# A change to a kernel

A Trainium2 kernel in raw Bass. Each change is traced through the code before it is run; then its result is given, and at the end why.

## The inputs

From the reference program:

~~~python
D_MODEL = 1024
BATCH = 1
SEQ = 512
DEPTH = 2
HEAD_DIM = 64
N_HEADS_A = 8
N_HEADS_B = 8
WIDTH_A = N_HEADS_A * HEAD_DIM
WIDTH_B = N_HEADS_B * HEAD_DIM
DILATED_CONFIGS = ((128, 1), (512, 4), (2048, 16))
SEG = 128
Q_BLOCK = 128
RET_HEADS = 4
RET_QK_DIM = D_MODEL // RET_HEADS
RET_V_DIM = 2 * D_MODEL // RET_HEADS
RET_CHUNK = 128
MLP_HIDDEN = 4 * D_MODEL
RMS_EPS = 1e-6
GN_EPS = 1e-6
EVEN_IN = 3 * WIDTH_A + 3 * WIDTH_B + N_HEADS_B
ODD_IN = 6 * D_MODEL
N_EVEN = (DEPTH + 1) // 2
N_ODD = DEPTH // 2
kernel_name = "hybrid_dilated_fox_retention_trunk"
_drawn_inputs = setup_inputs
def setup_inputs(seed: int = 0) -> dict:
    key = jax.random.key(seed)
    ks = jax.random.split(key, 12)
    f32 = jnp.float32
    out_scale = (2.0 * DEPTH) ** -0.5
    def dense(k, shape, fan_in, scale=1.0):
        return jax.random.normal(k, shape, f32) * (scale * fan_in ** -0.5)
    return {
        "x": jax.random.normal(ks[0], (BATCH, SEQ, D_MODEL), f32),
        "norm_mix_g": 1.0 + 0.02 * jax.random.normal(ks[1], (DEPTH, D_MODEL), f32),
        "norm_ffn_g": 1.0 + 0.02 * jax.random.normal(ks[2], (DEPTH, D_MODEL), f32),
        "even_w_in": dense(ks[3], (N_EVEN, D_MODEL, EVEN_IN), D_MODEL),
        "even_b_f": 2.0 + 0.5 * jax.random.normal(ks[4], (N_EVEN, N_HEADS_B), f32),
        "even_w_out": dense(ks[5], (N_EVEN, WIDTH_A + WIDTH_B, D_MODEL), WIDTH_A + WIDTH_B, out_scale),
        "odd_w_in": dense(ks[6], (N_ODD, D_MODEL, ODD_IN), D_MODEL),
        "odd_w_out": dense(ks[7], (N_ODD, 2 * D_MODEL, D_MODEL), 2 * D_MODEL, out_scale),
        "ffn_w_in": dense(ks[8], (DEPTH, D_MODEL, MLP_HIDDEN), D_MODEL),
        "ffn_w_out": dense(ks[9], (DEPTH, MLP_HIDDEN, D_MODEL), MLP_HIDDEN, out_scale),
        "final_g": 1.0 + 0.02 * jax.random.normal(ks[10], (D_MODEL,), f32),
    }
def setup_inputs(seed=0):
    import zlib
    import numpy as np
    out = dict(_drawn_inputs(seed))
    spreads = {}
    factors = {'norm_mix_g': 3.677, 'norm_ffn_g': 3.289, 'final_g': 2.927}
    for name, (base, spread) in spreads.items():
        noise = np.random.default_rng([zlib.crc32(name.encode()), seed]).standard_normal(out[name].shape)
        drawn = base * np.exp(spread * noise) if base else spread * noise
        out[name] = jnp.asarray(drawn.astype(out[name].dtype))
    for name, factor in factors.items():
        out[name] = (out[name] * factor).astype(out[name].dtype)
    return out
~~~

## The kernel

This version passes the check below. Parts that the changes do not touch are left out, as marked.

~~~python
from contextlib import ExitStack
import numpy as np
import concourse.bass as bass
from concourse import mybir
F32 = mybir.dt.float32
F32R = mybir.dt.float32r
BF16 = mybir.dt.bfloat16
ALU = mybir.AluOpType
ACT = mybir.ActivationFunctionType
P = 128
S = 512
D = 1024
TT = S // P
KT = D // P
HD = 64
# ... lines 16 to 20 left out
CHUNKS = HID // D
# ... lines 22 to 25 left out
PAN_O = 8
PAN_END = PAN_O + 4 * RH
JOB_O = 4 * PAN_O + 1
JOB_END = JOB_O + 20 * RH
AEV_O = 24
LEV_O = 16
DEV_O = 9
DEV_END = DEV_O + 8 * RH
A11, A12, S1, S4, S2, S3, A22 = ("A11", "A12", "S1", "S4", "S2", "S3", "A22")
B11, B21, T1, B22, T2, T3, T4 = ("B11", "B21", "T1", "B22", "T2", "T3", "T4")
# ... lines 36 to 48 stand in the diff
PAIRS = ((0, 1), (2, 3), (0, 2), (1, 3))
MLP_END_ORDER = (2, 3, 0, 1)
# ... lines 51 to 54 left out
    if norm in (0, 2):
# ... lines 56 to 63 left out
def use_done(use, t=1):
# ... lines 65 to 67 left out
def added(g, i, t=1):
    return 14 * g + 2 * i + t + 1
# ... lines 70 to 77 stand in the diff
GATE_JOB = 4
GATE_COLS = 32 + NFOX
# ... lines 80 to 113 left out
OFF = {3: 0, 2: 512, 1: 896, 0: 1152}
# ... lines 115 to 119 left out
def out_order(at, q):
    return (q % 2, q // 2) if isinstance(at, int) else (q // 4, q % 4)
def trunk(nc, x_in, norm_mix_g, norm_ffn_g, even_w_in, even_b_f, even_w_out, odd_w_in, odd_w_out,
# ... lines 123 to 131 left out
    with ExitStack() as ctx:
        def sb(name, shape, dt=F32):
            return ctx.enter_context(nc.sbuf_tensor(name, shape, dt))
        def sem(name):
            return ctx.enter_context(nc.semaphore(name))
# ... lines 137 to 140 left out
        x = sb("x", [P, TT, D])
# ... lines 142 to 148 left out
        x_q = nc.alloc_sbuf_tensor_at("x_q", [P, TT * D], F32R, offset=x_at)
# ... lines 150 to 197 left out
        LOW, HIGH = slice(0, 256), slice(256, 512)
        H_BLOCK = {A11: 0, A12: 1, A22: 3, S1: 4, S4: 5, S2: 6, S3: 7}
        def a_blocks(stage):
            first, second = hf[:, 0:4], hf[:, 4:8]
# ... lines 202 to 210 left out
        def panel_part(s, a, k):
            return w_slots[PAIRS[s][k // 4]][:, a, k % 4, :]
# ... lines 213 to 216 left out
        def residual_part(i, t):
            rows, cols = PRODUCTS[i][4]
            return x[:, 2 * rows + t, 512 * cols:512 * cols + 512]
        def hidden_part(j, b, tokens):
            return hf[:, 4 * j + 2 * b:4 * j + 2 * b + 2, tokens]
        def pair_of(first, b):
            return bank[first + b][:, :].rearrange("p (k n) -> p k n", k=2)
# ... lines 224 to 226 left out
        y_sb = arena[:, 6656:8704].rearrange("p (t n) -> p t n", t=TT)
# ... lines 228 to 232 left out
        bank = [ctx.enter_context(nc.psum_tensor(f"bank{i}", [P, 512], F32)) for i in range(8)]
# ... lines 234 to 236 left out
        job_done = sem("job_done")
        aev = sem("aev")
        lev = sem("lev")
        dev = sem("dev")
        x_landed = [sem(f"x_landed{t}") for t in range(TT)]
# ... lines 242 to 286 left out
        t_made = {v: [sem(f"t_made_{v}_{half}") for half in range(2)] for v in (T1, T2, T3, T4)}
        h_copied = sem("h_copied")
# ... lines 289 to 295 stand in the diff
        s_made = sem("s_made")
        a_hi = sem("a_hi")
# ... lines 298 to 317 left out
        def _(sp):
            def load_x(t):
                sp.dma_start(x[:, t, :], x_tiles[t]).then_inc(x_landed[t], 16)
            def quarter(n, c, srcs):
                if isinstance(n, int) and n == PAN_O:
# ... lines 323 to 331 left out
                elif not (isinstance(n, int) and n == 0):
                    sp.wait_ge(lo_split, 4 * n + c - 3)
                for e, src in enumerate(srcs):
                    dst = raw[:, c, e, :]
                    if len(src.shape) == 3:
                        dst = dst.rearrange("p (w n) -> p w n", w=2)
                    sp.dma_start(dst, src).then_inc(raw_landed[c], 16)
# ... lines 339 to 346 left out
            def e_panel(n):
# ... lines 348 to 350 left out
                if kind == "qk":
# ... lines 352 to 355 left out
            first = e_panel(0)
            quarter(0, 0, first[0:2])
            quarter(0, 1, first[2:4])
            load_x(1)
            for c in range(2, 4):
                quarter(0, c, first[2 * c:2 * c + 2])
            load_x(2)
            load_x(3)
            with nc.allow_non_contiguous_dma(reason="eight biases, one a partition"):
                for dst, src in ((causal, c_causal), (delta, c_delta), (lncount, c_lncount),
                                 (bias_f[:, :], even_b_f.rearrange("a f -> f a"))):
                    sp.dma_start(dst, src).then_inc(const_landed, 16)
# ... lines 368 to 372 left out
            for t in range(TT):
                load_x(t)
            def block_in(stage, name, k, n):
                layer, c = stage // (2 * CHUNKS), stage // 2 % CHUNKS
                tile = 2 if name == "B12" else raw_tile(stage, name)
                for half in range(2):
                    if stage % (2 * CHUNKS) == 0:
                        if tile < 2:
                            sp.wait_ge(lo_split, 4 * ((PAN_O, PAN_END)[layer] - 1) + 2 * tile + half + 1)
                        else:
                            sp.wait_ge(job_done, (JOB_O - 4, JOB_END - 8)[layer])
# ... lines 384 to 398 left out
                    src = w[r0 + 256 * half:r0 + 256 * half + 256, c0:c0 + 512].rearrange("(k p) n -> p k n", p=P)
                    dst = raws[tile][:, 1024 * half:1024 * half + 1024].rearrange("p (k n) -> p k n", k=2)
                    sp.dma_start(dst, src).then_inc(m_landed[2 * tile + half], 16)
# ... lines 402 to 425 left out
            for t in range(TT - 1):
                sp.wait_ge(xn_ready, 16 + t + 1)
                sp.dma_start(out_tiles[token_tile(4, t)], xn_end[:, t % 2, :]).then_inc(out_saved[t % 2], 16)
            for f in range(2):
                half = slice(512 * f, 512 * f + 512)
                sp.wait_ge(xn_ready, 16 + TT + f)
                sp.dma_start(out_tiles[token_tile(4, TT - 1)][:, half], xn_end[:, 1, half]).then_inc(out_saved[1], 16)
# ... lines 433 to 435 left out
        def _(pe):
            def job(parity, stat, mov, slot_waits, kts=KT, first=None):
                for k in range(kts):
                    slot_waits(k)
                    for n, (a, b) in enumerate(PASSES):
                        mm = pe.matmul(bank[parity][:, :] if first is None else bank[parity][0:first, :],
                                       stat(k, a), mov(k, b),
                                       start=(k == 0 and n == 0), stop=(k == kts - 1 and n == 2))
                mm.then_inc(job_done, 1)
# ... lines 445 to 451 left out
            def turn_xn(norm, t):
                pe.wait_ge(xn_ready, 4 * norm + t + 1)
                for b in range(2):
                    if t >= 2:
                        if norm in (1, 3):
                            pe.wait_ge(h_copied, 8 * (norm // 2) + 2 * (t - 2) + b + 1)
                        else:
                            pe.wait_ge(hT_lo, ht_count(norm, t - 2, b))
                    dst = bank[4 + 2 * (t % 2) + b]
                    for k in range(4):
                        mm = pe.transpose(dst[:, P * k:P * k + P],
                                          xn_of(norm)[:, t % 2, P * (4 * b + k):P * (4 * b + k) + P], ident[:, :])
                    mm.then_inc(xnT_done, 1)
            def first_panel():
                for turn, half in enumerate((1, 0)):
                    pe.wait_ge(hT_lo, HT_BASE[2] + 4 * turn + 4)
                    for q in range(4):
                        if turn == 0 and q in (1, 2):
                            turn_xn(2, 1 + q)
                        if turn == 0 and q >= 2:
                            pe.wait_ge(p_added, added(CHUNKS - 1, 6, q - 2))
                        c = 256 * half
                        for k in range(KT):
# ... lines 475 to 481 stand in the diff
                            mm.then_inc(job_done, 1)
            def first_stage(g, i):
# ... lines 484 to 491 stand in the diff
                    else:
# ... lines 493 to 498 stand in the diff
                            pe.wait_ge(dev, 5 if layer == 0 else DEV_END)
# ... lines 500 to 504 left out
                    elif i == 2:
                        if g % CHUNKS:
                            pe.wait_ge(p_added, added(g - 1, 3, b))
# ... lines 508 to 516 stand in the diff
                        for k in range(4):
                            if b == 0 and m == 0 and k % 2 == 0:
                                pe.wait_ge(m_lo, 2 * use + k // 2 + 1)
                            for n, (p, q) in enumerate(PASSES):
                                c = P * (2 * b + m)
                                mm = pe.matmul(bank[first + b][:, 256 * m:256 * m + 256],
# ... lines 523 to 525 left out
                    mm.then_inc(p_done, 1)
            def second_stage(g, i, t):
                first, starts, (dg, before), _, _, _ = PRODUCTS[i]
                use = 14 * g + 7 + i
# ... lines 530 to 536 stand in the diff
                    pe.wait_ge(h_copied, 8 * (g // CHUNKS) + 8)
                if t == 0:
                    pe.wait_ge(a_lo, 7 * g + i + 1)
                for k in range(4):
                    if t == 0 and k % 2 == 0:
                        pe.wait_ge(m_lo, 2 * use + k // 2 + 1)
                    for n, (a, b) in enumerate(PASSES):
                        mm = pe.matmul(bank[first + t][:, :], a_ring[a_slot(g, i)][:, a, k, P * t:P * t + P],
                                       w_slots[use_slot(use)][:, b, k, :],
                                       start=(starts and k == 0 and n == 0), stop=(k == 3 and n == 2), skip_group_check=True)
# ... lines 547 to 555 stand in the diff
                        if g == CHUNKS - 1 and i == 6:
                            if t == 0:
                                pe.wait_ge(p_added, added(g, 3))
                            turn_xn(2, t)
# ... lines 560 to 566 left out
            def scores_unit(h, u):
# ... lines 568 to 571 left out
                if u == 0:
                    pe.wait_ge(lev, e_lev(e_job_of(h // 2, 1)))
# ... lines 574 to 581 left out
                for tb in UNITS[u]:
                    n = P * (tb + 1)
                    tokens = slice(P * tb, P * tb + P)
                    pe.matmul(dst[:, col:col + n], q_stack[:, st, head, tokens], k_stack[:, st, head, 0:n],
                              start=True, stop=False)
                    mm = pe.matmul(dst[:, col:col + n], q_stack[:, st, head, tokens], k_lo[:, st, head, 0:n],
                                   start=False, stop=not fox)
                    if fox:
                        mm = pe.matmul(dst[:, col + n - P:col + n], ident_bf[:, :], causal_bf[:, :],
                                       start=False, stop=True)
                    col += n
                mm.then_inc(score_done, 1)
# ... lines 594 to 596 left out
            def turn_prob(h, u):
# ... lines 598 to 603 left out
                for tb in UNITS[u]:
                    for s in range(tb + 1):
                        mm = pe.transpose(dst[:, col:col + P], prob[:, h % 2, OFF[tb] + P * s:OFF[tb] + P * s + P],
                                          ident[:, :])
                        col += P
                mm.then_inc(ptT_done, 1)
            def gather_values(h):
# ... lines 611 to 613 left out
                for u in range(3):
                    pt_wait(h, u)
                    for tb in UNITS[u]:
                        for s in range(tb + 1):
                            c = P * tb + HD * (h % 2)
                            o = OFF[tb] + P * s
                            mm = pe.matmul(bank[6][:, c:c + HD], probT[:, o:o + P],
                                           v_sb[:, s, HD * (h % 8):HD * (h % 8) + HD],
                                           start=(s == 0), stop=(s == tb))
                mm.then_inc(pv_done, 1)
            def turn_output(pair):
# ... lines 625 to 627 left out
                for t in range(TT):
                    mm = pe.transpose(bank[7][:, P * t:P * t + P], o_sb[:, P * t:P * t + P], ident[:, :])
                mm.then_inc(oT_done, 1)
            def out_part(j, ks):
                n = 6 + (j - e_first_job(6)) // 4
                w, t = (n + 1) % 2, (j - e_first_job(6)) % 4
                for k in ks:
# ... lines 635 to 638 left out
                    for i, (a, b) in enumerate(PASSES):
                        mm = pe.matmul(bank[out_bank(j)][:, :], oT[a][:, k, P * t:P * t + P], panel_part(w, b, k),
                                       start=(k == 0 and i == 0), stop=(k == KT - 1 and i == 2))
                if ks[-1] == KT - 1:
                    mm.then_inc(job_done, 1)
            def e_job_free(j):
# ... lines 645 to 651 left out
                elif p < 25:
                    pe.wait_ge(lev, e_lev(p))
                else:
                    pe.wait_ge(dev, 1 + p - 24)
            def value_part(q, c):
                pe.wait_ge(lo_split, c + 1)
                pe.wait_ge(hT_lo, 2 * q + 1 + c // 2)
                for k in (2 * c, 2 * c + 1):
                    for i, (a, b) in enumerate(PASSES):
                        mm = pe.matmul(bank[e_bank(q)][:, :], hT[a][:, k, P * q:P * q + P], panel_part(1, b, k),
                                       start=(k == 0 and i == 0), stop=(k == KT - 1 and i == 2))
                if c == 3:
                    mm.then_inc(job_done, 1)
# ... lines 665 to 676 left out
            def project(j, k, stat, mov):
                if k == 0:
                    e_job_free(j)
                for i, (a, b) in enumerate(PASSES):
                    mm = pe.matmul(bank[e_bank(j)][:, :], stat(k, a), mov(k, b), start=(k == 0 and i == 0),
                                   stop=(k == KT - 1 and i == 2))
                if k == KT - 1:
                    mm.then_inc(job_done, 1)
            pe.wait_ge(wf_lo, 1)
            e_job_free(GATE_JOB)
            for k in range(KT):
                mm = pe.matmul(bank[GATE_JOB % 2][0:GATE_COLS, :], wf_stack[:, k, :], hT[0][:, k, :],
# ... lines 689 to 693 left out
            mm.then_inc(job_done, 1)
            def k_tile(j, k):
# ... lines 696 to 706 left out
                if E_PANELS[n][0] == "v":
                    project(j, k, lambda k, a: hT[a][:, k, P * q:P * q + P], lambda k, b: panel_part(w, b, k))
                else:
                    c = 256 * (q % 2) + P * (q // 2)
                    project(j, k, lambda k, a: panel_part(w, a, k)[:, c:c + P], lambda k, b: hT[b][:, k, :])
# ... lines 712 to 740 left out
            for j in range(29, 33):
                e_job_free(j)
                out_part(j, range(KT))
                if j in (30, 31):
                    turn_xn(1, j - 30)
            for g in range(CHUNKS):
                mlp(g)
            def r_free(h, stage, q):
                if stage == "qk":
                    if q < 2:
                        pe.wait_ge(aev, AEV_O + 12 * h - 1 + q)
                        pe.wait_ge(dev, DEV_O + 8 * (h - 2) + 7 + q)
# ... lines 753 to 759 stand in the diff
                    else:
                        pe.wait_ge(aev, AEV_O + 12 * h + 7 + q)
                elif q >= 2:
                    pe.wait_ge(dev, DEV_O + 8 * (h - 1) + q - 1)
                elif isinstance(h, int) and h == RH:
# ... lines 765 to 767 left out
            def r_qk(h, n, s):
                for q in range(4):
                    r_free(h, "qk", q)
                    job((JOB_O + q) % 2, lambda k, a: panel_part(s, a, k)[:, P * q:P * q + P], lambda k, b: hT[b][:, k, :],
                        quarter_wait(n) if q == 0 else nowait)
            def r_vg(h, n, s, stage):
                for q in range(4):
                    r_free(h, stage, q)
                    job((JOB_O + q) % 2, lambda k, a: hT[a][:, k, P * q:P * q + P], lambda k, b: panel_part(s, b, k),
                        quarter_wait(n) if q == 0 else nowait)
            def r_scores(h):
                for s in range(4):
                    if s == 0:
                        pe.wait_ge(lev, LEV_O + 8 * h + 4)
# ... lines 782 to 784 left out
                    for k in range(2):
                        for i, (a, b) in enumerate(PASSES):
                            mm = pe.matmul(bank[2 + s % 2][:, 0:n], rq_parts[:, a, 1, k, P * s:P * s + P],
                                           rq_parts[:, b, 0, k, S - n:S],
                                           start=(k == 0 and i == 0), stop=(k == 1 and i == 2))
                    mm.then_inc(rs_done, 1)
            def r_values(h):
                pe.wait_ge(lev, LEV_O + 8 * h + 8)
                for t in range(4):
                    pe.wait_ge(att_ready, 4 * h + t + 1)
                    if not (isinstance(h, int) and h == 0):
                        pe.wait_ge(yT_lo, 4 * h - 3 + t)
                    for s in range(t + 1):
                        o = ATT_OFF[s] + P * (t - s)
                        for i, (a, b) in enumerate(PASSES):
                            mm = pe.matmul(bank[4 + t][:, :], att_parts[:, a, o:o + P], rv_parts[b][:, s, :],
                                           start=(s == 0 and i == 0), stop=(s == t and i == 2))
                    mm.then_inc(ro_done, 1)
            def r_turn(h):
                for k in range(4):
                    for t in range(4):
                        if k == 0:
                            pe.wait_ge(y_ready, 4 * h + t + 1)
                        mm = pe.transpose(bank[4 + k][:, P * t:P * t + P], y_sb[:, t, P * k:P * k + P], ident[:, :])
                    mm.then_inc(yT_done, 1)
            def r_out(h, n, s, at):
                for q in range(8):
# ... lines 812 to 817 left out
                    job((JOB_O + q) % 2, lambda k, a: yT[a][:, k, P * t:P * t + P],
                        lambda k, b: panel_part(s, b, 2 * k + f), waits, kts=4)
                    if isinstance(at, int) and q in (4, 6):
                        turn_xn(3, (q - 4) // 2)
# ... lines 822 to 839 left out
        def _(act):
            def split(n, c, slot, first_job=None):
# ... lines 842 to 844 left out
                nc.scalar.activation(panel_quarter(slot, 0, c), raw[:, c], ACT.Copy).then_inc(hi_split, 1)
            def square_sum(norm, t):
# ... lines 847 to 860 left out
                if norm == 4 and t == TT - 1:
# ... lines 862 to 865 left out
            def half_sum():
                act.wait_ge(p_added, added(2 * CHUNKS - 1, 5))
                act.wait_ge(ss_ready, 16 + TT - 2)
                act.wait_ge(var_ready, 17)
                nc.scalar.activation(junk_end[:, 512:D], x[:, token_tile(4, TT - 1), 512:D], ACT.Square,
                                     accum_out=ssum[:, 0:1]).then_inc(half_square, 1)
            def hT_parts(norm, t):
                for b in range(2):
                    act.wait_ge(xnT_done, 8 * norm + 2 * t + b + 1)
                    c = P * token_tile(norm, t)
                    nc.scalar.activation(hT[0][:, 4 * b:4 * b + 4, c:c + P],
                                         bank[4 + 2 * (t % 2) + b][:, :].rearrange("p (k n) -> p k n", k=4),
                                         ACT.Copy).then_inc(hT_hi, 1)
            def h_parts(norm, t):
                for b in range(2):
                    act.wait_ge(xnT_done, 8 * norm + 2 * t + b + 1)
                    src = bank[4 + 2 * (t % 2) + b][:, :].rearrange("p (k n) -> p k n", k=4)
                    if t < 2 or b == 1:
                        block, c = (b if t < 2 else H_BLOCK[A22]), P * (t % 2)
                        nc.scalar.activation(h_ops[:, block, 0, :, c:c + P], src, ACT.Copy).then_inc(hT_hi, 1)
                    nc.scalar.activation(hf[:, 4 * b:4 * b + 4, P * t:P * t + P], src, ACT.Copy).then_inc(h_copied, 1)
            def h_sum_hi(layer, op):
                act.wait_ge(s_made, sums_of(layer) + (S1, S2, S4, S3).index(op) + 1)
                nc.scalar.activation(h_ops[:, H_BLOCK[op], 0], a_source(0, op), ACT.Copy).then_inc(hs_hi, 1)
            def w_hi(stage, i, half):
                use, value = 7 * stage + i, VALUES[stage % 2][i]
                layer = use // LAYER_USES
                if use % LAYER_USES < W_SLOTS:
                    act.wait_ge(job_done, (JOB_O, JOB_END)[layer] - (4, 8)[layer] * (i == 0))
                else:
                    act.wait_ge(p_done, use_done(use - W_SLOTS))
                tile = raw_tile(stage, value)
                if value in t_made:
                    act.wait_ge(t_made[value][half], 16 * stage + 16)
                else:
                    act.wait_ge(m_landed[2 * tile + half], 16 * stage + 16)
                nc.scalar.activation(w_flat(use_slot(use), 0, half), raws[tile][:, 1024 * half:1024 * half + 1024],
                                     ACT.Copy).then_inc(m_hi, 1)
            def w_hi_both(stage, i):
                w_hi(stage, i, 0)
                w_hi(stage, i, 1)
            def part_copy(g, n, b):
                act.wait_ge(p_done, use_done(14 * g + (0, 2, 3)[n], b))
                if g % CHUNKS:
                    act.wait_ge(a_lo, 7 * g)
                elif n == 0:
# ... lines 912 to 919 stand in the diff
                nc.scalar.activation(block, block, ACT.Relu).then_inc(m_relu, 1)
            def relu_last(g, b):
# ... lines 922 to 928 stand in the diff
                    act.wait_ge(m_relu, 3 * g + n + 1)
                else:
                    act.wait_ge(last_relu, 2 * g + 2)
                nc.scalar.activation(block, block, ACT.Square).then_inc(m_square, 1)
            def operand_hi(g, i):
# ... lines 934 to 942 left out
                nc.scalar.activation(a_ring[a_slot(g, i)][:, 0], a_source(1, op), ACT.Copy).then_inc(a_hi, 1)
            def mlp(g):
# ... lines 945 to 968 stand in the diff
                w_hi_both(stage, 6)
                w_hi_both(stage + 1, 0)
                relu(g, 1)
                square(g, 1)
                relu(g, 2)
                square(g, 2)
                operand_hi(g, 0)
                operand_hi(g, 1)
                w_hi(stage + 1, 1, 0)
                relu_last(g, 0)
                w_hi(stage + 1, 1, 1)
                relu_last(g, 1)
                square(g, 3)
                operand_hi(g, 2)
                w_hi_both(stage + 1, 2)
                for i in range(3, 7):
                    operand_hi(g, i)
                    w_hi_both(stage + 1, i)
                if not last:
                    w_hi_both(stage + 2, 0)
                    w_hi_both(stage + 2, 1)
# ... lines 990 to 1010 left out
            def norm_tiles(norm):
# ... lines 1012 to 1014 left out
                h_parts(norm, 0)
# ... lines 1016 to 1024 stand in the diff
            hT_parts(0, 0)
# ... lines 1026 to 1035 left out
            nc.scalar.activation(wf_stack[:, :, 0:32].rearrange("p k (a n) -> p k a n", a=4),
                                 wf.rearrange("p k (a n) -> p k a n", a=1).to_broadcast([P, KT, 4, NFOX]),
                                 ACT.Copy).then_inc(wf_hi, 1)
# ... lines 1039 to 1047 left out
            def output_hi(pair):
                act.wait_ge(oT_done, pair + 1)
                nc.scalar.activation(oT[0][:, pair, :], bank[7][:, :], ACT.Copy).then_inc(oT_hi, 1)
            def copy_turned(g, u):
                act.wait_ge(ptT_done, 3 * g + u + 1)
                o, n = OFF[UNITS[u][0]], (512, 384, 384)[u]
                nc.scalar.activation(probT[:, o:o + n], bank[4 + (3 * g + u) % 2][:, 0:n],
                                     ACT.Copy).then_inc(pt_s, 1)
# ... lines 1056 to 1063 left out
            for n, (kind, i) in enumerate(E_PANELS):
                for q in range(4):
# ... lines 1066 to 1068 left out
                    elif q < 2:
                        w_hi(0, 0, q)
                    if kind == "v":
# ... lines 1072 to 1076 left out
                        nc.scalar.activation(v_sb[:, q, :], bank[e_bank(j)][:, :], ACT.Copy).then_inc(aev, 1)
                    if kind == "qk":
# ... lines 1079 to 1082 left out
                        st, src = pair % 2, bank[j % 2]
                        for head, own in enumerate(ROWS):
                            if which == 0:
                                last = nc.scalar.activation(q_stack[own, st, head, :], src[own, :], ACT.Copy,
                                                            scale=HD ** -0.5)
                            else:
                                for rows in ROWS:
                                    last = nc.scalar.activation(k_stack[rows, st, head, :], src[own, :], ACT.Copy)
# ... lines 1091 to 1093 left out
                if n == 0:
                    act.wait_ge(job_done, GATE_JOB + 1)
                    nc.scalar.activation(gate[:, 2, :], bank[GATE_JOB % 2][32:GATE_COLS, :], ACT.Copy
# ... lines 1097 to 1106 left out
                mlp(g)
            def r_evac(h, n, s, stage, jobs):
# ... lines 1109 to 1115 stand in the diff
                        dst = (rv_parts[0] if stage == "v" else y_sb)[:, q, :]
                    nc.scalar.activation(dst, src, ACT.Silu if stage == "g" else ACT.Copy).then_inc(aev, 1)
            def r_att_hi(h):
                for s in range(4):
                    o, n = ATT_OFF[s], S - P * s
                    act.wait_ge(att_prod, 4 * h + s + 1)
                    nc.scalar.activation(att_parts[:, 0, o:o + n], att_tmp[:, s % 2, 0:n], ACT.Copy).then_inc(att_hi, 1)
            def r_scale(h):
                for t in range(4):
                    act.wait_ge(gn_r, 4 * h + t + 1)
                    act.wait_ge(y_part, 4 * h + t + 1)
                    nc.scalar.activation(y_sb[:, t, :], y_sb[:, t, :], ACT.Copy,
                                         scale=gn_rstd[:, t:t + 1]).then_inc(y_ready, 1)
            def r_turn(h):
                for k in range(4):
                    act.wait_ge(yT_done, 4 * h + k + 1)
                    nc.scalar.activation(yT[0][:, k, :], bank[4 + k][:, :], ACT.Copy).then_inc(yT_hi, 1)
# ... lines 1133 to 1136 left out
            r_evac(0, PAN_O, 3, "qk", JOB_O)
            r_evac(0, PAN_O + 1, 2, "v", JOB_O + 4)
            r_att_hi(0)
            r_evac(0, PAN_O + 2, 3, "g", JOB_O + 8)
            r_scale(0)
            with act.Fori(1, RH) as h:
                jb = JOB_O - 8 + 20 * h
                r_evac(h, PAN_O - 1 + 4 * h, 2, "qk", jb)
# ... lines 1145 to 1151 left out
            w_hi_both(2 * CHUNKS, 0)
# ... lines 1153 to 1156 left out
        def _(dve):
# ... lines 1158 to 1161 left out
            def variance(norm, t):
                dve.wait_ge(ss_ready, 4 * norm + t + 1)
                if norm == 4 and t == TT - 1:
# ... lines 1165 to 1169 left out
            def normed(norm, t):
# ... lines 1171 to 1177 left out
                halves = 2 if norm == 4 and t == TT - 1 else 1
# ... lines 1179 to 1203 left out
            def w_lo(stage, i, half):
                use = 7 * stage + i
                dve.wait_ge(m_hi, 2 * use + half + 1)
                nc.vector.tensor_tensor(w_flat(use_slot(use), 1, half),
                                        raws[raw_tile(stage, VALUES[stage % 2][i])][:, 1024 * half:1024 * half + 1024],
                                        w_flat(use_slot(use), 0, half).bitcast(F32), ALU.subtract).then_inc(m_lo, 1)
# ... lines 1210 to 1284 left out
            for n, (kind, i) in enumerate(E_PANELS):
                for q in range(4):
# ... lines 1287 to 1289 left out
                    if kind == "qk":
                        pair, which = 2 * i + q // 2, q % 2
                        dve.wait_ge(aev, e_aev(j))
                        st, src = pair % 2, bank[j % 2]
                        for head, own in enumerate(ROWS):
                            if which == 0:
                                last = nc.vector.scalar_tensor_tensor(
                                    out=q_stack[ROWS[1 - head], st, head, :], in0=src[own, :], scalar=HD ** -0.5,
                                    in1=q_stack[own, st, head, :].bitcast(F32), op0=ALU.mult, op1=ALU.subtract)
                            else:
                                last = nc.vector.tensor_tensor(k_lo[own, st, head, :], src[own, :],
                                                               k_stack[own, st, head, :].bitcast(F32), ALU.subtract)
                        last.then_inc(lev, 1)
                    if kind == "out":
# ... lines 1304 to 1308 left out
                        elif q < 2:
                            w_lo(0, 0, q)
# ... lines 1311 to 1316 stand in the diff
                        step(*st)
                if n == 5:
                    for st in TAIL:
                        step(*st)
                if n == 0:
# ... lines 1322 to 1328 left out
                    nc.vector.tensor_scalar(gate[:, 3, :], gate[:, 0, :], 0.0, None, ALU.min).then_inc(gate_min, 1)
                    dve.wait_ge(gate_min, 1)
# ... lines 1331 to 1338 stand in the diff
                if which == S1:
                    nc.vector.tensor_tensor(s_tmp, a["21"], a["22"], ALU.subtract).then_inc(s_made, 1)
# ... lines 1341 to 1356 left out
            def h_sum_lo(layer, op):
                dve.wait_ge(hs_hi, 4 * layer + (S1, S4, S2, S3).index(op) + 1)
# ... lines 1359 to 1367 stand in the diff
            def hidden_operand_sum(g, which):
                if which == S1:
# ... lines 1370 to 1386 left out
            def add_product(g, i, t):
                dg, before = PRODUCTS[i][3]
# ... lines 1389 to 1392 left out
                product = bank[PRODUCTS[i][0] + t][:, :]
                if PRODUCTS[i][5]:
# ... lines 1395 to 1397 left out
            def w_lo_both(stage, i):
                w_lo(stage, i, 0)
                w_lo(stage, i, 1)
            def mlp(g):
# ... lines 1402 to 1424 stand in the diff
                hidden_sum(g, 1, 1)
                w_lo_both(stage + 1, 0)
                hidden_sum(g, 2, 0)
                hidden_sum(g, 2, 1)
# ... lines 1429 to 1432 left out
                w_lo_both(stage + 1, 1)
# ... lines 1434 to 1436 left out
                w_lo_both(stage + 1, 2)
# ... lines 1438 to 1440 left out
                w_lo_both(stage + 1, 3)
# ... lines 1442 to 1444 left out
                w_lo_both(stage + 1, 4)
# ... lines 1446 to 1448 left out
                w_lo_both(stage + 1, 5)
# ... lines 1450 to 1453 left out
                w_lo_both(stage + 1, 6)
                add_product(g, 4, 1)
                if not last:
                    w_lo(stage + 2, 0, 0)
                    add_product(g, 5, 0)
                    w_lo(stage + 2, 0, 1)
                    add_product(g, 5, 1)
                    w_lo_both(stage + 2, 1)
# ... lines 1462 to 1494 left out
                for c in range(4):
                    split(n + 1, c, 5 - s)
# ... lines 1497 to 1503 stand in the diff
                        hi, lo = (rv_parts[a][:, q, :] for a in range(2))
                    dve.wait_ge(aev, AEV_O + 12 * h + (0 if stage == "qk" else 4) + q + 1)
                    nc.vector.tensor_tensor(lo, src[:, :], hi.bitcast(F32), ALU.subtract).then_inc(lev, 1)
            def r_decay(h, table_row):
                def product(s):
                    n = S - P * s
                    if s == 0 and isinstance(h, int):
# ... lines 1511 to 1557 left out
            def r_out(n, s, jobs, norm=None):
                for q in range(8):
                    f, t = out_order(norm, q)
                    residual((JOB_O + q) % 2, f, t, jobs + q + 1)
                    if q % 2 == 0 and norm is None:
                        split(n + 1, q // 2, 5 - s)
                    elif q in (0, 2):
                        w_lo(2 * CHUNKS, 0, q // 2)
# ... lines 1566 to 1576 stand in the diff
            r_lo(0, PAN_O + 1, 2, "v")
            r_decay(0, lambda n: decay[:, 0, 0:n])
            r_split(PAN_O + 2, 3)
            r_norm(0)
            with dve.Fori(1, RH) as h:
                jb = JOB_O - 8 + 20 * h
                r_lo(h, PAN_O - 1 + 4 * h, 2, "qk")
# ... lines 1584 to 1590 left out
            r_out(PAN_O + 15, 2, JOB_O + 72, norm=3)
# ... lines 1592 to 1594 left out
        def _(pool):
# ... lines 1596 to 1603 left out
            def inv_std(norm, tiles=range(TT)):
# ... lines 1605 to 1633 left out
            def add_tile(stage, value, half, dst, src):
                part = slice(1024 * half, 1024 * half + 1024)
                pool.dma_start(raws[dst][:, part], raws[src][:, part], accum_op=ALU.add).then_inc(t_made[value][half], 16)
# ... lines 1637 to 1654 left out
            def weight_sums(layer):
                norm, first = 2 * layer + 1, 2 * CHUNKS * layer
# ... lines 1657 to 1713 left out
~~~

## The check

Each version is built for the chip and then run in the instruction-level simulator with its race detector on. The run must end, and the outputs must be finite and agree with the reference within bounds. A version can fail by a data race, a semaphore race, a deadlock, NaN or inf, wrong values, a read of memory that it has not written, or a refusal by the build. The simulator fills memory that was never written with NaN and refuses most reads of bytes that still belong to an earlier tile.

## Change 1, to the kernel above

~~~diff
--- before.py
+++ after.py
@@ -36,13 +36,13 @@
 FIRST = ((A11, B11), (A12, B21), (S1, T1), (S4, B22), (S2, T2), (S3, T3), (A22, T4))
 SECOND = ((A11, B11), (S1, T1), (A12, B21), (S4, B22), (S2, T2), (S3, T3), (A22, T4))
 VALUES = (tuple(b for _, b in FIRST), tuple(b for _, b in SECOND))
-PRODUCTS = ((2, True, (-1, 6), (-1, 2), (1, 0), False),
+PRODUCTS = ((0, True, (-1, 6), (-1, 2), (1, 0), False),
             (4, True, (-1, 3), (-1, 5), (0, 1), False),
             (6, True, (-1, 2), (0, 0), (1, 0), False),
             (4, False, (0, 1), (-1, 4), (1, 1), False),
-            (2, False, (0, 0), (0, 3), (1, 1), True),
-            (2, False, (0, 4), (0, 1), (0, 1), True),
-            (2, False, (0, 5), (-1, 6), (0, 0), False))
+            (0, False, (0, 0), (0, 3), (1, 1), True),
+            (0, False, (0, 4), (0, 1), (0, 1), True),
+            (0, False, (0, 5), (-1, 6), (0, 0), False))
 LAYER_USES = 14 * CHUNKS
 W_SLOTS = 3
 A_SLOTS = 3
@@ -70,8 +70,7 @@
 def raw_tile(stage, value):
     third, fourth = (1, 3) if stage % 2 == 0 else (3, 1)
     return {B11: 0, T1: 0, T2: 0, B21: third, T4: third, T3: 2, B22: fourth}[value]
-def first_x(g):
-    return 2 if g % CHUNKS == 0 else 0
+FIRST_X, FIRST_Z, FIRST_Y = 2, 0, 4
 def sums_of(layer):
     return 4 * (CHUNKS + 1) * layer
 E_PANELS = [("v", 0), ("qk", 0), ("qk", 1), ("qk", 2), ("v", 1), ("qk", 3), ("out", 0), ("out", 1)]
@@ -289,7 +288,7 @@
         hs_hi = sem("hs_hi")
         hs_lo = sem("hs_lo")
         h_summed = sem("h_summed")
-        part_copied = sem("part_copied")
+        part_copied = [sem(f"part_copied{n}") for n in range(3)]
         m_relu = sem("m_relu")
         last_relu = sem("last_relu")
         m_square = sem("m_square")
@@ -475,7 +474,7 @@
                             if turn == 0 and q == 0 and k % 2 == 0:
                                 pe.wait_ge(lo_split, 4 * PAN_O + k // 2 + 1)
                             for i, (a, b) in enumerate(PASSES):
-                                mm = pe.matmul(bank[q][:, c:c + 256], panel_part(3, a, k)[:, P * q:P * q + P],
+                                mm = pe.matmul(bank[(q + 2) % 4][:, c:c + 256], panel_part(3, a, k)[:, P * q:P * q + P],
                                                hT[b][:, k, c:c + 256],
                                                start=(k == 0 and i == 0), stop=(k == KT - 1 and i == 2))
                         if turn == 1:
@@ -484,8 +483,7 @@
                 layer, use = g // CHUNKS, 14 * g + i
                 norm = 2 * layer + 1
                 op, value = FIRST[i]
-                x_bank, z_bank = first_x(g), 2 - first_x(g)
-                first = (x_bank, z_bank, 4, 4, x_bank, x_bank, x_bank)[i]
+                first = (FIRST_X, FIRST_Z, FIRST_Y, FIRST_Y, FIRST_X, FIRST_X, FIRST_X)[i]
                 if g % CHUNKS == 0:
                     if op in (S1, S4, S2, S3):
                         pe.wait_ge(hs_lo, 4 * layer + (S1, S4, S2, S3).index(op) + 1)
@@ -493,6 +491,9 @@
                         pe.wait_ge(hT_lo, ht_count(norm, *{A11: (1, 0), A12: (1, 1), A22: (3, 1)}[op]))
                 for b in range(2):
                     if i == 0:
+                        if g % CHUNKS == 0 and b == 1:
+                            turn_xn(norm, 2)
+                            turn_xn(norm, 3)
                         if g % CHUNKS:
                             pe.wait_ge(last_relu, 2 * (g - 1) + b + 1)
                         else:
@@ -508,9 +509,9 @@
                         else:
                             pe.wait_ge(h_copied, 8 * layer + 6)
                     elif i == 3:
-                        pe.wait_ge(part_copied, 6 * g + 2 + b + 1)
+                        pe.wait_ge(part_copied[1], 2 * g + b + 1)
                     elif i == 4:
-                        pe.wait_ge(part_copied, 6 * g + b + 1)
+                        pe.wait_ge(part_copied[0], 2 * g + b + 1)
                     else:
                         pe.wait_ge(h_summed, 6 * g + 2 * (i - 4) + b + 1)
                     for m in range(2):
@@ -530,7 +531,7 @@
                 if g % CHUNKS or dg == 0:
                     pe.wait_ge(p_added, added(g + dg, before, t))
                 elif i == 0:
-                    pe.wait_ge(last_relu, 2 * g + t + 1)
+                    pe.wait_ge(h_summed, 6 * g + t + 1)
                 elif i == 1:
                     pe.wait_ge(h_summed, 6 * g + 4)
                 else:
@@ -547,9 +548,6 @@
                 mm.then_inc(p_done, 1)
             def mlp(g):
                 for i in range(7):
-                    if g % CHUNKS == 0 and i == 1:
-                        turn_xn(2 * (g // CHUNKS) + 1, 2)
-                        turn_xn(2 * (g // CHUNKS) + 1, 3)
                     first_stage(g, i)
                 for i in range(7):
                     for t in range(2):
@@ -753,7 +751,7 @@
                     else:
                         pe.wait_ge(lev, LEV_O + 8 * h + q - 1)
                 elif stage == "v":
-                    pe.wait_ge(lev, LEV_O + 8 * h + 3 + q)
+                    pe.wait_ge(lev, LEV_O + 8 * h + (max(4, 3 + q) if isinstance(h, int) else 3 + q))
                 elif stage == "g":
                     if q < 2:
                         pe.wait_ge(lev, LEV_O + 8 * h + 7 + q)
@@ -912,8 +910,8 @@
                     act.wait_ge(s_made, sums_of(g // CHUNKS) + 4)
                 elif n == 2:
                     act.wait_ge(hs_lo, 4 * (g // CHUNKS) + 2)
-                first, (j, tokens) = (first_x(g), 4, 4)[n], ((0, LOW), (1, HIGH), (1, LOW))[n]
-                nc.scalar.activation(hidden_part(j, b, tokens), pair_of(first, b), ACT.Copy).then_inc(part_copied, 1)
+                first, (j, tokens) = (FIRST_X, FIRST_Y, FIRST_Y)[n], ((0, LOW), (1, HIGH), (1, LOW))[n]
+                nc.scalar.activation(hidden_part(j, b, tokens), pair_of(first, b), ACT.Copy).then_inc(part_copied[n], 1)
             def relu(g, n):
                 block = a_blocks(1)[("22", "21", "11")[n]]
                 act.wait_ge(h_summed, 6 * g + 2 * n + 2)
@@ -922,7 +920,7 @@
                 act.wait_ge(p_done, use_done(14 * g + 6, b))
                 if g % CHUNKS == 0:
                     act.wait_ge(hs_lo, 4 * (g // CHUNKS) + 4)
-                nc.scalar.activation(hidden_part(0, b, HIGH), pair_of(first_x(g), b), ACT.Relu).then_inc(last_relu, 1)
+                nc.scalar.activation(hidden_part(0, b, HIGH), pair_of(FIRST_X, b), ACT.Relu).then_inc(last_relu, 1)
             def square(g, n):
                 block = a_blocks(1)[("22", "21", "11", "12")[n]]
                 if n < 3:
@@ -945,24 +943,28 @@
                 stage, last = 2 * g, g % CHUNKS == CHUNKS - 1
                 if g % CHUNKS == 0:
                     h_sum_hi(g // CHUNKS, S1)
-                    w_hi_both(stage, 2)
+                    w_hi_both(stage, 3)
                     h_sum_hi(g // CHUNKS, S4)
+                    part_copy(g, 1, 0)
                     h_sum_hi(g // CHUNKS, S2)
-                    w_hi_both(stage, 3)
+                    part_copy(g, 1, 1)
+                    w_hi_both(stage, 4)
                     h_sum_hi(g // CHUNKS, S3)
                     part_copy(g, 0, 0)
                     part_copy(g, 0, 1)
+                    relu(g, 0)
+                    square(g, 0)
                 else:
                     w_hi_both(stage, 2)
                     part_copy(g, 0, 0)
                     part_copy(g, 0, 1)
                     w_hi_both(stage, 3)
-                w_hi(stage, 4, 0)
-                relu(g, 0)
-                w_hi(stage, 4, 1)
-                part_copy(g, 1, 0)
-                square(g, 0)
-                part_copy(g, 1, 1)
+                    w_hi(stage, 4, 0)
+                    relu(g, 0)
+                    w_hi(stage, 4, 1)
+                    part_copy(g, 1, 0)
+                    square(g, 0)
+                    part_copy(g, 1, 1)
                 w_hi_both(stage, 5)
                 part_copy(g, 2, 0)
                 part_copy(g, 2, 1)
@@ -1016,9 +1018,10 @@
                 square_sum(norm, 2)
                 h_parts(norm, 1)
                 square_sum(norm, 3)
-                w_hi(stage, 1, 0)
+                w_hi_both(stage, 1)
+                w_hi(stage, 2, 0)
                 h_parts(norm, 2)
-                w_hi(stage, 1, 1)
+                w_hi(stage, 2, 1)
                 h_parts(norm, 3)
             square_sum(0, 0)
             split(0, 0, 1)
@@ -1109,7 +1112,7 @@
                 for q in range(4):
                     split(n + 1, q, 5 - s, jobs if q == 0 else None)
                     act.wait_ge(job_done, jobs + q + 1)
-                    src = bank[q if isinstance(h, int) and stage == "qk" else (JOB_O + q) % 2][:, :]
+                    src = bank[(q + 2) % 4 if isinstance(h, int) and stage == "qk" else (JOB_O + q) % 2][:, :]
                     if stage == "qk":
                         dst = rq_parts[:, 0, q // 2, q % 2, :]
                     else:
@@ -1311,6 +1314,9 @@
                     if kind == "out" and i == 1:
                         variance(1, q)
                         normed(1, q)
+                        if q == TT - 1:
+                            w_lo(0, 1, 0)
+                            w_lo(0, 1, 1)
                         if q >= 1:
                             h_parts(1, q - 1)
                     for st in STEPS.get(j, []):
@@ -1331,8 +1337,6 @@
                     dve.wait_ge(gate_ln, 1)
                     nc.vector.tensor_tensor_scan(negc, gate[:, 1, :], gate[:, 3, :], 0.0, ALU.add,
                                                  ALU.subtract).then_inc(negc_ready, 1)
-            w_lo(0, 1, 0)
-            w_lo(0, 1, 1)
             h_parts(1, TT - 1)
             def operand_sum(stage, count, which):
                 a = a_blocks(stage)
@@ -1359,9 +1363,9 @@
                 nc.vector.tensor_tensor(h_ops[:, H_BLOCK[op], 1], a_source(0, op), h_ops[:, H_BLOCK[op], 0].bitcast(F32),
                                         ALU.subtract).then_inc(hs_lo, 1)
             def hidden_sum(g, n, b):
-                other = (2 - first_x(g), first_x(g), first_x(g))[n]
+                other = (FIRST_Z, FIRST_X, FIRST_X)[n]
                 j, tokens = ((0, LOW), (1, LOW), (1, HIGH))[n]
-                dve.wait_ge(part_copied, 6 * g + (0, 4, 2)[n] + b + 1)
+                dve.wait_ge(part_copied[(0, 2, 1)[n]], 2 * g + b + 1)
                 dve.wait_ge(p_done, use_done(14 * g + (1, 4, 5)[n], b))
                 v = hidden_part(j, b, tokens)
                 nc.vector.tensor_tensor(v, v, pair_of(other, b), ALU.add if n == 0 else ALU.subtract).then_inc(h_summed, 1)
@@ -1402,23 +1406,27 @@
                 stage, last, layer = 2 * g, g % CHUNKS == CHUNKS - 1, g // CHUNKS
                 if g % CHUNKS == 0:
                     h_sum(layer, S1)
+                    w_lo_both(stage, 2)
                     h_sum_lo(layer, S1)
-                    w_lo_both(stage, 2)
                     h_sum(layer, S2)
                     h_sum(layer, S4)
+                    w_lo(stage, 3, 0)
                     h_sum_lo(layer, S4)
+                    w_lo(stage, 3, 1)
                     h_sum_lo(layer, S2)
                     h_sum(layer, S3)
-                    w_lo_both(stage, 3)
+                    w_lo_both(stage, 4)
                     h_sum_lo(layer, S3)
+                    hidden_sum(g, 0, 0)
+                    hidden_sum(g, 0, 1)
                 else:
                     add_product(g - 1, 6, 0)
                     add_product(g - 1, 6, 1)
                     w_lo_both(stage, 2)
                     w_lo_both(stage, 3)
-                hidden_sum(g, 0, 0)
-                hidden_sum(g, 0, 1)
-                w_lo_both(stage, 4)
+                    hidden_sum(g, 0, 0)
+                    hidden_sum(g, 0, 1)
+                    w_lo_both(stage, 4)
                 w_lo_both(stage, 5)
                 w_lo_both(stage, 6)
                 hidden_sum(g, 1, 0)
@@ -1497,7 +1505,7 @@
             def r_lo(h, n, s, stage):
                 for q in range(4):
                     split(n + 1, q, 5 - s)
-                    src = bank[q if isinstance(h, int) and stage == "qk" else (JOB_O + q) % 2]
+                    src = bank[(q + 2) % 4 if isinstance(h, int) and stage == "qk" else (JOB_O + q) % 2]
                     if stage == "qk":
                         hi, lo = (rq_parts[:, a, q // 2, q % 2, :] for a in range(2))
                     else:
@@ -1566,11 +1574,12 @@
                     if norm is not None and f == 1:
                         variance(norm, t)
                         normed(norm, t)
+                        if t == TT - 1:
+                            w_lo(2 * CHUNKS, 1, 0)
+                            w_lo(2 * CHUNKS, 1, 1)
                         if t >= 1:
                             h_parts(norm, t - 1)
                 if norm is not None:
-                    w_lo(2 * CHUNKS, 1, 0)
-                    w_lo(2 * CHUNKS, 1, 1)
                     h_parts(norm, TT - 1)
             dve.wait_ge(decay_landed, 16)
             r_lo(0, PAN_O, 3, "qk")
~~~

### Trace

1. The hunks in order.
- PRODUCTS: second-stage products 0, 4, 5, 6 move from banks 2/3 to 0/1.
- `first_x(g)` becomes the constants X=2, Z=0, Y=4.
- `part_copied` becomes three semaphores, one per n.
- `first_panel`: job q goes to `bank[(q + 2) % 4]`.
- `first_stage`: constant banks. The turns of tiles 2 and 3 move between b=0 and b=1 of product 0. Waits on `part_copied[1]` and `[0]`.
- `second_stage` i=0 at layer start: waits `h_summed` instead of `last_relu`.
- `r_free` "v": `max(4, 3+q)` for an int h.
- ACT: part copies, relu and `w_hi` reordered at layer start. `norm_tiles` does uses 1 and 2.
- DVE: `w_lo(…,1,…)` moves before `h_parts(…,TT-2)`, and sums and splits are reordered.
- `r_evac` and `r_lo`: banks follow `(q + 2) % 4`.

2. Bank rotation, g=0. X was already 2 and Z already 0, so the first stage keeps its banks. Second-stage product 0 now starts in banks 0/1, last read by `hidden_sum(0,0,t)` through `FIRST_Z`. Is that read finished? PE waits `h_summed >= 6g + t + 1`, which is 1 and 2, exactly those two sums. Closed.

3. Bank rotation, g=1. X at banks 2/3: the last reader was `relu_last(0,b)`, and PE waits `last_relu >= 2(g-1)+b+1`, values 1 and 2. Nothing else in the MLP uses 2/3 now. Z at 0/1 overwrites the products of g=0. The i=1 wait is in omitted lines, but Z at g>0 formerly lay in banks 2/3, where those products were, so the relation between the two is unaltered. Product 0 at g=1 then overwrites Z. Its operand wait `a_lo >= 7g+1` concerns SECOND's A11, a hidden block late in the ACT relu/square chain, which begins with `relu(g,0)` waiting `h_summed >= 6g+2`. So the Z reads are over.

4. Split `part_copied`. Old offsets were 0, 2, 4 for n=0, 1, 2. `hidden_sum` waited (0,4,2), so n = 0, 2, 1, matching `(0, 2, 1)[n]`. PE i=3 waited offset 2, now `[1]`; i=4 waited offset 0, now `[0]`. Each semaphore gains 2 per g, so `2g+b+1` is reached exactly by copy b. With a single counter the old offsets would name the wrong copies in the new order at layer start; three remove that. Two more semaphores are needed; the total cannot be formed from the printed lines.

5. Early `part_copy(g,1,·)` at layer start. It writes `hf[:, 4+2b:6+2b, 256:512]`, which is A22 of the layer input (`h_parts` puts t>=2, b=1 there). In the visible branches n=0 waits `s_made` +4 and n=2 waits `hs_lo` +2, with nothing for n=1. Can a later sum or split still read A22? The only printed sum reading it is S1, `a["21"]` with `a["22"]` into `s_tmp`. ACT has passed `h_sum_hi(S4)`, meaning `s_made` +3, so S1, S2 and S4 are all made; p_done for use 2 also implies `hs_lo` +1. The remaining sum is S3, and its source lines are omitted.

6. Could S2 be stored in the A22 block? Copy b=0 precedes `h_sum_hi(S2)`, so that would corrupt it. The guards indicate the storage: the A12 block is released at `hs_lo` +2 (S4), the A21 block at `hs_lo` +4 (S3), and the A11 block at `s_made` +4. S1 is in `s_tmp`, and `h_sum(S2)` comes after `h_sum_lo(S1)`, as reuse of `s_tmp` would require. The assignment lines are left out, so this remains the residual risk. FIRST's A22 operand itself is read from `h_ops`, not hf.

7. Deadlock at layer start, step by step. ACT: h_parts(1), `w_hi_both(1)` waiting job_done 33 (PE reaches it at job 32, independent of ACT's later work), `w_hi(2,0)`, h_parts(2), `w_hi(2,1)`, h_parts(3). DVE after normed(1,3): `w_lo(0,1)` needs m_hi 3 and 4, issued before ACT's h_parts(2). PE i=0, b=0 needs m_lo 1, 2 (DVE at q=0, 1) and the A11 operands (h_parts(1,1) on DVE at q=2); then it turns tiles 2 and 3. DVE h_parts(1,2) therefore gets its data. T1 in `w_hi(2)` needs Pool's `t_made`; B11's low split is finished early on DVE, though Pool's order is omitted. No cycle appears in the printed lines.

8. Continue. DVE: S1, `w_lo` use 2 (m_hi 5, 6), `S1` lo (hs_hi 1). PE then runs i=1 and i=2. ACT: hi S1, `w_hi` use 3 waiting p_done of use 0, whose b=1 follows the turns; these wait only on copies already made. Hi S4 needs s_made +3, and DVE produces it before `w_lo(3,0)`. `part_copy(1,0)` needs p_done of use 2, whose inputs exist. Hi S2, copy b=1, `w_hi` use 4 (p_done use 1), hi S3. DVE: S4 lo, S2 lo, S3, `w_lo` 4 (m_hi 9, 10), S3 lo, hidden_sum 0 after `part_copied[0]` = 1, 2 and use 1. ACT's relu(0) waits h_summed 2. Every wait is met by an earlier item, and m_hi and m_lo are still incremented in use order.

9. Turns inside product 0. `turn_xn` uses banks 4 to 7 and does not touch banks 2/3. Bank 2 finished its group for b=0 before them. Product i=2 in banks 4/5 waits `h_copied` +6, the copy of t=2, b=1. Closed.

10. `first_panel`. q=0, 1 use banks 2, 3, the final X banks, last read by relu_last, which precedes the second stage's last operands. q=2, 3 use banks 0, 1 and wait `added(CHUNKS-1, 6, q-2)`, the last product there. The evacuations on ACT and DVE use the same formula. Next job "v" q=0 uses bank (33+0)%2 = 1, which held qk q=3 and needs lev +4; q=1 uses bank 0, qk q=2, lev +3. `max(4, 3+q)` gives 4, 4, 5, 6, the last two being v's q=0 and q=1. `r_scores` in banks 2/3 waits lev +4. In the Fori, h is not an int and the old expression remains.

11. Layer 1. r_out takes `(q % 2, q // 2)`, so t=3, f=1 is q=7; `w_lo` use 1 then waits on ACT's `w_hi`, which needs job_done JOB_END, reached by the same last job. Slots 0 to 2 are free at that count, so `w_hi` of use 2 ahead of h_parts(2) is safe too. Operands keep their engines and memories.

12. Weighing: banks, counts and orders all close in the printed lines. The riskiest new access is the early write of the A22 block, closed for S1, S2 and S4 by `act.wait_ge(s_made, …)` in `h_sum_hi(S4)`; S2's storage and Pool's order rest on omitted lines. The forecast is a pass.

Verdict before the run: it passes the check (chance of passing: 80 in 100).

### Result

The version passed the check. It also gave the right result on a Trainium2 chip.

## Why change 1 passed

A near version failed with a data race:

~~~text
PsumBankConflict: PSUM bank conflict (core 0): PE WRITE(bank1) and the earlier Activation READ(bank1) both use PSUM bank 1, partitions 0-31, and nothing orders them: the earlier instruction is Activation instruction #440 and engine PE is only synchronized with Activation instructions through #438.
Prior Instruction I-9490 : ACT Activation wait:S[job_done]>=38 out=[dt.float32r@arena_r_set+4096:[[8192, 128], [1, 512]]] in=[dt.float32@bank1_set:[[512, 128], [1, 512]], 0, 1, 0] func=ActivationFunctionType.Copy  update:S[aev]++1
[cut]
~~~

From that version to this one:

~~~diff
--- before.py
+++ after.py
@@ -752,5 +752,5 @@
                         pe.wait_ge(lev, LEV_O + 8 * h + q - 1)
                 elif stage == "v":
-                    pe.wait_ge(lev, LEV_O + 8 * h + (4 if isinstance(h, int) else 3 + q))
+                    pe.wait_ge(lev, LEV_O + 8 * h + (max(4, 3 + q) if isinstance(h, int) else 3 + q))
                 elif stage == "g":
                     if q < 2:
~~~

The narrow place is the hand-over from the rotated `first_panel` banks to the "v" jobs. There `r_free` waits on `lev` at `LEV_O + 8 * h` plus `max(4, 3 + q)`, which is 4, 4, 5, 6.

The "v" jobs use `bank[(JOB_O + q) % 2]`, so banks 1, 0, 1, 0. Job q=0 overwrites qk job 3, now in bank (3+2)%4 = 1, and needs +4. Job q=1 overwrites qk job 2 in bank 0, for which +3 is enough. Jobs q=2 and q=3 reuse the banks of "v" jobs 0 and 1, and need +5 and +6.

The near version waited for 4 at every q, so q=2 and q=3 had no guard for "v" jobs 0 and 1. Its message shows the Activation read of bank 1 with `job_done` >= 38. That is `jobs + q + 1` with `jobs` = JOB_O + 4 = 37, the read of "v" job 0. The PE write is not identified; it is likely "v" job 2, the next job in bank 1.

In the passing version +5 comes from `r_lo`, whose subtract first waits on `aev` for that Activation read, so one wait covers both readers. The bank mapping comes from the code. The rule that two engines must be ordered on one bank and quadrant is in the message and the Trainium skill's PSUM page.

The trace in hindsight. The forecast was right. Step 10 decided it for the place that the near version broke: it recounts 4, 4, 5, 6 and calls the last two "v's q=0 and q=1". It leaves out that `r_lo` also waits on `aev`, which is what orders the Activation read. Step 8 overstates one point: the turns do not wait only on copies, since `turn_xn` first waits on `xn_ready`; ACT has by then passed `h_parts` of both tiles, so the conclusion stands. Steps 5 and 6 rest on left-out lines for what S3 reads and where S2 is stored, step 3 on the unprinted wait of product 1, and step 7 on Pool's order. The run settles the doubts about deadlock, wrong values and semaphore count for this version. It found no fault in the early write of the A22 block, but does not show where S2 lies. Step 12 ranked that write riskiest; the near version's failure was at the `lev` wait.

To carry over. When a phase's PSUM banks are rotated and the next phase alternates two banks, list for each of its jobs the last job in the same bank and check that the wait covers every reader of it, including jobs of the new phase itself.
